# A change to a kernel

A Trainium2 kernel in raw Bass. Each change is traced through the code before it is run; then its result is given, and at the end why.

## The inputs

From the reference program:

~~~python
D_MODEL = 1024
BATCH = 1
SEQ = 512
DEPTH = 2
CTX_LEN = 256
GRID_W = 64
N_BRANCH = 4
BRANCH_W = D_MODEL // N_BRANCH
MLA_HEADS = 4
MLA_NOPE = 64
MLA_ROPE = 32
MLA_V = 64
MLA_Q_LORA = 256
MLA_KV_LORA = 128
ML_HEADS = 4
ML_DH = 64
ML_CONV = 3
ML_CHUNK = 64
GLA_HEADS = 4
GLA_DK = 32
GLA_DV = 64
GLA_RANK = 16
GLA_TAU = 16.0
GLA_CHUNK = 64
DIFF_HEADS = 4
DIFF_DQK = 32
DIFF_DV = 64
ROPE_DIM = 32
ROPE_BASE = 10000.0
Q_BLOCK = 128
N_EXPERTS = 16
EC_CAPACITY = 2
EXPERT_FF = 1408
NEG_BIG = -1e30
EPS = 1e-6
MLA_COLS = (MLA_Q_LORA, MLA_KV_LORA, MLA_ROPE)
ML_COLS = (2 * ML_HEADS * ML_DH, ML_HEADS * ML_DH, ML_HEADS * ML_DH, 2 * ML_HEADS, 2 * ML_HEADS)
GLA_COLS = (GLA_HEADS * GLA_DK, GLA_HEADS * GLA_DK, GLA_HEADS * GLA_DV, GLA_HEADS * GLA_DV, 2 * GLA_RANK)
DIFF_COLS = (DIFF_HEADS * 2 * DIFF_DQK, DIFF_HEADS * 2 * DIFF_DQK, DIFF_HEADS * DIFF_DV)
MIXER_COLS = (sum(MLA_COLS), sum(ML_COLS), sum(GLA_COLS), sum(DIFF_COLS))
N_IN = sum(MIXER_COLS)
~~~

The reference program's inputs, by name, type and shape:

~~~text
x: float32 [1, 512, 1024]
c: float32 [1, 1024]
ctx: float32 [1, 256, 1024]
c_ctx: float32 [1024]
w_ada: float32 [2, 1024, 6144]
b_ada: float32 [2, 6144]
g_mix_pre: float32 [2, 1024]
g_mix_post: float32 [2, 1024]
g_ffn_pre: float32 [2, 1024]
g_ffn_post: float32 [2, 1024]
w_in: float32 [2, 1024, 3024]
g_q_lat: float32 [2, 256]
w_uq: float32 [2, 256, 384]
g_kv_lat: float32 [2, 128]
w_ukv: float32 [2, 128, 512]
w_conv: float32 [2, 3, 512]
b_conv: float32 [2, 512]
b_igate: float32 [2, 2, 4]
b_fgate: float32 [2, 2, 4]
g_mlstm_out: float32 [2, 256]
w_alpha2: float32 [2, 2, 16, 128]
b_alpha: float32 [2, 2, 128]
g_gla_out: float32 [2, 256]
diff_lambda: float32 [2, 4, 32]
g_diff_out: float32 [2, 256]
w_branch: float32 [2, 4, 256, 1024]
w_gate: float32 [2, 1024, 4096]
b_gate: float32 [2, 4096]
w_out: float32 [2, 1024, 1024]
w_router: float32 [2, 1024, 16]
w_e_gate: float32 [2, 16, 1024, 1408]
w_e_up: float32 [2, 16, 1024, 1408]
w_e_down: float32 [2, 16, 1408, 1024]
~~~

## The kernel

This version passes the check below. Parts that the changes do not touch are left out, as marked.

~~~python
import math
from contextlib import ExitStack
import numpy as np
import concourse.bass as bass
from concourse import mybir
F32 = mybir.dt.float32
ALU = mybir.AluOpType
AF = mybir.ActivationFunctionType
AX = mybir.AxisListType
P = 128
D = 1024
KD = D // P
CTX, LAT = 256, 512
T = CTX + LAT
# ... lines 15 to 20 left out
CAP_L, CAP_C = 2 * LAT // NE, 2 * CTX // NE
# ... lines 22 to 24 left out
SLOTS = 3
SLOT = KD * 512
# ... lines 27 to 36 left out
for _L in range(DEPTH):
    for _i, _name in enumerate(layer_pieces(_L)):
# ... lines 39 to 91 left out
        self.eng, self.sems, self.own = eng, sems, own
# ... lines 93 to 102 left out
    def nth(self, name, by=1):
        return self.value(name, by)
# ... lines 105 to 110 left out
def hybrid_layers(nc, I, out, stop=None):
    ctx = ExitStack()
    with ctx:
        def sb(name, cols):
            return ctx.enter_context(nc.sbuf_tensor(name, [P, cols], F32))
# ... lines 116 to 118 left out
        ring = sb("ring", SLOTS * SLOT)
# ... lines 120 to 135 left out
        psum = ctx.enter_context(nc.psum_tensor("psum", [P, 4096], F32))
        banks = [psum[:, i * 512:(i + 1) * 512] for i in range(8)]
# ... lines 138 to 144 left out
        names = ["dve_order", "act_order", "pool_order", "a_done", "a_free", "d_done", "d_free", "x_free", "row_free", "pv_done",
                 "g_done", "g_free", "s_done", "s_free", "t_done", "t_free", "wbr0", "wbr1", "x_saved", "x_back", "ml_stored", "ml_bc0", "ml_bc1", "ml_bc2", "ml_bc3",
# ... lines 147 to 153 left out
        sems = {n: ctx.enter_context(nc.semaphore(n)) for n in names}
        def source(L, name):
            if name[:3] == "ada":
                l, p = divmod(int(name[3:]), PIECES_ADA)
                return 512, I["w_ada"][l, :, 512 * p:512 * (p + 1)]
            if name[:2] == "mg":
                c0 = int(name[2]) * D + int(name[3]) * 512
                return 512, I["w_gate"][L, :, c0:c0 + 512]
            if name[:2] == "wo":
                c0 = int(name[2]) * 512
                return 512, I["w_out"][L, :, c0:c0 + 512]
            i = ("mla0", "ml0", "ml1", "gl0", "gl1", "df0", "df1").index(name)
            c0 = sum(W_IN_SPLIT[:i])
            return W_IN_SPLIT[i], I["w_in"][L, :, c0:c0 + W_IN_SPLIT[i]]
        EXP_W = (512, 512, 512, 512, 384, 384)
        EXP_DOWN = (4, 4, 3)
        def slot(n, w=512, k=KD):
            s = (n % SLOTS) * SLOT
            return ring[:, s:s + k * w].rearrange("p (k n) -> p k n", k=k)
        def run(n, cols):
            s = (n % SLOTS) * SLOT
            return ring[:, s:s + cols]
        w_in = [sems[f"w_in{i}"] for i in range(SLOTS)]
        def landings(n):
            return 16 * (n // SLOTS + 1)
        marks = {}
        rings = {"a": [(0, tuple(range(8)))], "d": [(0, (3, 4, 5))], "g": [(0, (6, 7))], "t": [(0, (6, 7))]}
        def ring_bank(kind, n):
            start, of = [r for r in rings[kind] if r[0] <= n][-1]
            return banks[of[(n - start) % len(of)]]
        def score_bank(maps, i):
            if maps == 2:
# ... lines 186 to 191 stand in the diff
            return list(range(CT if L == DEPTH - 1 else 0, NT))
        def chunks(L):
            return range(CTX if L == DEPTH - 1 else 0, T, 256)
        def unit(L, u):
            n_, r = divmod(u, KD * len(chunks(L)))
            dt, x = divmod(r, len(chunks(L)))
            return n_, dt, chunks(L)[x]
        def branch_units(L):
            return KD * len(chunks(L))
        def ml_quota(L):
            m = (branch_units(L) - ML_GAP - ML_END) // 4
            assert 4 * m + ML_GAP + ML_END == branch_units(L)
            head = [sum(j == k * NT // m for k in range(m)) for j in range(NT)]
            return head * 4
        MG_ROWS = 6
        def xn_first(L):
            return 1 + sum(len(qtiles(l)) + NT for l in range(L))
        ML_GAP, ML_EARLY, ML_END, GL_END, DF_GAP, DF_END = 5, 2, 3, 2, 2, 2
        def gl_quota(L):
            q = [(6, 2, (1, 0, 1, 0, 1, 1)), (4, 2, (1, 0, 1, 0, 1, 1))] if len(chunks(L)) == 3 else \
                [(5, 1, (1, 0, 1, 0)), (3, 1, (1, 0, 1, 0))]
            assert sum(a + b + sum(x) for a, b, x in q) + GL_END == branch_units(L)
            return q
        def item_units(L, i):
            n = branch_units(L)
            return 1 if DF_GAP <= i < n - DF_END else 0
        def area(start, cols):
            assert start + cols <= WORK_W, (start, cols)
            return work[:, start:start + cols]
        def views(spec):
            at, d = 0, {}
            for n, w in spec:
                d[n] = area(at, w)
                at += w
# ... lines 226 to 233 left out
        o = 8 * T
        a_qtm = area(o, NT * 384).rearrange("p (t h c) -> p t h c", t=NT, h=4)
        a_ktm = area(o + NT * 384, NT * 384).rearrange("p (t h c) -> p t h c", t=NT, h=4)
        a_v = area(o + 2 * NT * 384, NT * 256).rearrange("p (t h c) -> p t h c", t=NT, h=4)
        a_kr = area(o + 2 * NT * 384 + NT * 256, NT * 32).rearrange("p (t c) -> p t c", t=NT)
        a_tmp = area(o + 2 * NT * 384 + NT * 256 + NT * 32, 4 * 16 * 16)
        a_P = area(o, 2 * T).rearrange("p (b t) -> p b t", b=2)
        a_PT = area(o + 2 * T, T)
        a_y = area(o + 3 * T, NT * 256).rearrange("p (t c) -> p t c", t=NT)
        a_sc = area(o + 3 * T + NT * 256, NT * 256)
        RAW = 4 * 772
        m_raw = area(0, RAW).rearrange("p (i t) -> p i t", i=4)
        m_W = area(0, 4 * T).rearrange("p (b d t) -> p b d t", b=2, d=2)
        m_qk = area(RAW, 4 * T).rearrange("p (i t) -> p i t", i=4)
        m_v = area(RAW + 4 * T, NT * 4 * 65).rearrange("p (t h c) -> p t h c", t=NT, h=4)
        o = RAW + 4 * T + NT * 260
        m_F = area(o, 2 * T).rearrange("p (d t) -> p d t", d=2)
        m_g = area(o + 2 * T, 2 * T).rearrange("p (d t) -> p d t", d=2)
        m_M = area(o + 4 * T, 2 * T).rearrange("p (d t) -> p d t", d=2)
        o += 6 * T
        m_tmp = area(o, T)
        m_gE = area(o + T, 192)
        m_y = area(o + T + 192, NT * 256).rearrange("p (t c) -> p t c", t=NT)
        m_sc = area(o + T + 192 + NT * 256, NT * 256)
        m_den = small[:, 640:652].rearrange("p (i t) -> p i t", i=2)
        m_bc = [m_sc, area(RAW + 4 * T + NT * 260, 2 * T), area(RAW + 6 * T + NT * 260, 2 * T), area(RAW + 8 * T + NT * 260, 2 * T)]
        m_bc = [x.rearrange("p (d t) -> p d t", d=2) for x in m_bc]
        gI, gF = area(13504, T), area(13504 + T, T)
        g_q, g_k = area(0, T), area(T, T)
        g_lg = area(2 * T, 2 * T).rearrange("p (d t) -> p d t", d=2)
        g_t1, g_t2 = area(4 * T, T), area(5 * T, T)
# ... lines 265 to 271 stand in the diff
        g_y = area(19 * T, NT * 256).rearrange("p (t c) -> p t c", t=NT)
        g_A = (area(21 * T, 512), g_t1[:, 0:512])
        g_sl = area(21 * T + 512, 256)
        g_sc = area(15 * T, NT * 256)
        d_q = area(17 * T, 2 * T).rearrange("p (i t) -> p i t", i=2)
        d_k = area(2 * T, 2 * T).rearrange("p (i t) -> p i t", i=2)
        d_v = area(4 * T, NT * 256).rearrange("p (t h c) -> p t h c", t=NT, h=4)
        d_y = area(6 * T, NT * 256).rearrange("p (t c) -> p t c", t=NT)
        d_sc = area(8 * T, NT * 256)
        d_tm = area(8 * T, NT * 512).rearrange("p (t c) -> p t c", t=NT)
        d_tmp = area(12 * T, 4 * 256)
        d_P = area(12 * T, 4 * T).rearrange("p (b m t) -> p b m t", b=2, m=2)
        d_PT = area(16 * T, T)
        o_y = area(0, NT * D).rearrange("p (t d) -> p t d", t=NT)
        o_junk = area(14 * D, 512)
        o_row = area(14 * D + 512, 2048).rearrange("p (j n) -> p j n", j=2)
        o_diag = area(6 * D, 2048).rearrange("p (j k c) -> p j k c", j=2, k=KD)
        o_x = area(8 * D, NT * D).rearrange("p (t d) -> p t d", t=NT)
        e_xn = area(0, NT * D).rearrange("p (t d) -> p t d", t=NT)
        e_junk = area(6 * D, 1024)
        e_aff = area(6 * D, 96).rearrange("p (t e) -> p t e", t=NT)
        e_pos = area(6 * D + 96, 96).rearrange("p (t e) -> p t e", t=NT)
        e_ys = area(7 * D, 1024)
        e_xs = area(14 * D, KD * CAPS).rearrange("p (k j) -> p k j", k=KD)
        e_hidT = area(14 * D + KD * CAPS, NF * CAPS).rearrange("p (f j) -> p f j", f=NF)
        xr = X.rearrange("p t d -> p (t d)")
        e_affT, e_wk, e_mk, e_cu = (xr[:, i * T:(i + 1) * T] for i in range(4))
        e_sel = xr[:, 0:NT * CAPS].rearrange("p (t j) -> p t j", t=NT)
        e_ta = xr[:, NT * CAPS:NT * (CAPS + 2)].rearrange("p (t c) -> p t c", t=NT)
        e_rows = xr[:, NT * (CAPS + 2):NT * (CAPS + 2) + D]
        e_hid = xr[:, 4 * T:4 * T + FF]
# ... lines 303 to 340 left out
        def _(pe):
            c = Order(pe, sems, None)
            st = {"a": 0, "d": 0, "g": 0, "s": 0, "t": 0, "unit": 0}
            def job(kind):
                n = st[kind]
                start, of = rings[kind][-1]
                if n - start >= len(of):
                    pe.wait_ge(sems[kind + "_free"], n - len(of) + 1)
                st[kind] = n + 1
                return ring_bank(kind, n)
            def ring(kind, of):
                pe.wait_ge(sems[kind + "_free"], st[kind])
                rings[kind].append((st[kind], of))
            def all_free(kind):
                pe.wait_ge(sems[kind + "_free"], st[kind])
# ... lines 356 to 358 left out
            def stir(kind, n):
                start, of = rings[kind][-1]
                if st[kind] - start >= len(of):
                    pe.wait_ge(sems[kind + "_free"], st[kind] - len(of) + 1)
                stir_bank(ring_bank(kind, st[kind]), n)
            def used(n, kind="a"):
                piece_done[n] = (kind + "_done", st[kind])
            def fm(w, c0, M, off, n):
                b = job("a")
# ... lines 368 to 370 left out
            def tm(w, c0, n, t):
                b = job("a")
# ... lines 373 to 375 left out
            def transpose_tiles(kind, src, tiles, rows=P):
                b = job(kind)
                for i, t in enumerate(tiles):
# ... lines 379 to 382 left out
            def norm_transposes(L, xn):
# ... lines 384 to 387 left out
                ring("a", (0, 1, 2))
            def turn_tile(t, xn):
                pe.wait_ge(sems["xn"], c.nth("xn"))
                for kk, kind in enumerate("at"):
                    b = job(kind)
# ... lines 393 to 395 left out
                marks["turned", t] = (st["a"], st["t"])
            def weights(n):
                pe.wait_ge(w_in[n % SLOTS], landings(n))
            def ada_rows(q):
                n = PIECE[0, f"ada{q}"]
                weights(n)
                b = job("a")
                w = slot(n)
                for k in range(KD):
                    at = 32 * (k % 2)
                    ins = pe.matmul(b[at:at + 32, :], s_sc[:, k, :], w[:, k, :], start=(k < 2), stop=(k >= KD - 2))
                ins.then_inc(sems["a_done"], 1)
                used(n)
            def ada_turn(q):
                pe.wait_ge(sems["mrow"], c.nth("mrow"))
                b = job("a")
# ... lines 412 to 415 left out
            def merge_units(L, count):
                for _ in range(count):
                    n_, dt, off = unit(L, st["unit"])
                    st["unit"] += 1
# ... lines 420 to 428 left out
                    b = job("g")
# ... lines 430 to 442 left out
            def mla(L):
# ... lines 444 to 451 left out
                def squares_of(rows, tiles):
                    b = job("a")
# ... lines 454 to 466 left out
                def queries(t):
                    b = job("d")
                    for i in range(2):
                        ins = pe.matmul(b[:, 0:384], a_ql[:, i, t * P:(t + 1) * P], uq[:, i, :], start=(i == 0), stop=(i == 1))
                    ins.then_inc(sems["d_done"], 1)
# ... lines 472 to 474 left out
                b = job("d")
                for t in range(NT):
                    ins = pe.transpose(b[:, t * 32:(t + 1) * 32], a_krf[0:32, t * P:(t + 1) * P], ident[0:32, 0:32])
                ins.then_inc(sems["d_done"], 1)
                for t in first[1:] + [t for t in QT if t < CT]:
                    queries(t)
                for t in range(NT):
                    b = job("a")
# ... lines 483 to 491 left out
                ring("d", (3, 4))
                ring("a", (2, 5))
# ... lines 494 to 498 left out
            def attention(L, items, maps, q, k, p, PT, v):
                def scores(i, it):
                    n = sum(n for _, n in key_pieces(it[1]))
                    if st["s"] >= groups:
                        pe.wait_ge(sems["s_free"], st["s"] - groups + 1)
                    st["s"] += 1
                    b = score_bank(maps, i)
                    for at in range(0, n, 512):
                        ln = min(n - at, 512)
                        for m in range(maps):
                            ins = pe.matmul(b[:, m, at:at + ln], q(it, m), k(it, m, at, ln), start=True, stop=True)
                    ins.then_inc(sems["s_done"], 1)
                def turn(i, it):
# ... lines 512 to 517 left out
                    marks[("T", L, maps, it)] = st["d"]
                def weigh(it):
                    pe.wait_ge(sems["d_free"], st["d"])
                    b = job("d")
# ... lines 522 to 525 left out
                    ins.then_inc(sems["d_done"], 1)
                pe.wait_ge(sems["s_free"], st["s"])
                groups = 3 - maps
                scores(0, items[0])
                if maps == 1:
                    scores(1, items[1])
                for i, it in enumerate(items):
                    if maps == 2:
                        if i + 1 < len(items):
                            scores(i + 1, items[i + 1])
# ... lines 536 to 540 left out
                    if i + 2 < len(items):
                        scores(i + 2, items[i + 2])
# ... lines 543 to 549 left out
                pe.wait_ge(sems["s_free"], st["s"])
                all_free("a")
                all_free("d")
                ring("a", (0, 1, 2))
                ring("d", (3, 4, 5))
            def mlstm(L):
# ... lines 556 to 568 left out
                ring("g", (0, 1, 2))
                merge_units(L, ML_GAP)
                pe.wait_ge(sems["ml_rows"], c.nth("ml_rows"))
                b = job("d")
                for part, src in enumerate((m_g, m_F)):
                    for d in range(2):
                        for t in range(NT):
                            at = part * 96 + (d * NT + t) * 8
                            ins = pe.transpose(b[:, at:at + 8], src[0:8, d, t * P:(t + 1) * P], ident[0:8, 0:8])
                ins.then_inc(sems["d_done"], 1)
                pe.wait_ge(sems["ml_qk"], c.nth("ml_qk"))
                quota = ml_quota(L)
                def products(h, j):
                    hp = (h % 2) * 64
                    for off, n in (QS if j < CT else QS[:1]):
                        b = job("d")
                        pe.matmul(b[:, 0:n], m_qk[hp:hp + 64, 2 + h // 2, j * P:(j + 1) * P],
                                       m_qk[hp:hp + 64, h // 2, off:off + n], start=True, stop=True).then_inc(sems["d_done"], 1)
# ... lines 587 to 600 left out
                            for t in ts:
                                ins = pe.matmul(banks[6 + d][:, t * 65:t * 65 + 65], m_W[:, j % 2, d, t * P:(t + 1) * P],
                                                m_v[:, j, h, :], start=(j == 0 and t == ts[0]),
                                                stop=(j == ml_last(d, t)), skip_group_check=True)
                        ins.then_inc(sems["pv_done"], 1)
                merge_units(L, ML_END)
                finish_transposes(m_y)
                pe.wait_ge(sems["x_free"], c.nth("x_free"))
                ring("g", (6, 7))
            def gla(L):
                n0 = PIECE[L, "gl0"]
                weights(n0)
                w = slot(n0, W_IN_SPLIT[3])
                for off, n in SEG:
                    fm(w, 0, 48, off, n)
                for off, n in QS:
                    fm(w, 48, P, off, n)
                for off, n in SEG:
                    fm(w, 48 + P, P, off, n)
                used(n0)
                weights(n0 + 1)
                w = slot(n0 + 1)
                for t in range(NT):
                    tm(w, 0, 512 if t in QT else 256, t)
                used(n0 + 1)
                all_free("a")
                quota = gl_quota(L)
                wa = pk("w_alpha").rearrange("p (d n) -> p d n", d=2)
                for d in range(2):
                    for off, n in SEG:
# ... lines 631 to 640 stand in the diff
                    pe.wait_ge(sems["d_free"], st["d"])
                    for i in range(11):
                        ch = gla_chunk(d, i)
                        t, r = ch // 2, (ch % 2) * 64
                        b = job("d")
                        pe.matmul(b[:, 0:256], g_ke[r:r + 64, t * P:(t + 1) * P], g_v[r:r + 64, t, :],
                                       start=True, stop=True).then_inc(sems["d_done"], 1)
                        if i == 5:
                            merge_units(L, at_states // 2)
# ... lines 650 to 663 stand in the diff
                        for r in range(2):
                            pe.matmul(b[r * 64:r * 64 + 64, 0:256], g_qd[:, t * P + r * 64:t * P + r * 64 + 64],
                                      g_S[:, 2 * t + r, :], start=True, stop=False, skip_group_check=True)
                        for h in range(4):
                            ins = pe.matmul(b[:, h * 64:h * 64 + 64], g_A[i % 2][:, h * P:(h + 1) * P],
                                            g_v[:, t, h * 64:h * 64 + 64], start=False, stop=True, skip_group_check=True)
# ... lines 670 to 677 stand in the diff
                w = slot(n0)
                for t in range(NT):
                    tm(w, 0, 512, t)
                used(n0)
                weights(n0 + 1)
                w = slot(n0 + 1, 256)
                for t in range(NT):
                    tm(w, 0, 256, t)
                used(n0 + 1)
                merge_units(L, DF_GAP)
                stir("a", 7)
                pe.wait_ge(sems["mla_rope"], c.nth("mla_rope"))
                for i in range(2):
                    for off, n in QS:
                        transpose_tiles("a", lambda t: d_tm[:, t, i * P:(i + 1) * P], seg_tiles(off, n))
                    for off, n in SEG:
                        transpose_tiles("a", lambda t: d_tm[:, t, 256 + i * P:256 + (i + 1) * P], seg_tiles(off, n))
                all_free("a")
                def q(it, m):
                    r = it[0] % 2 * 64 + 32 * m
                    return d_q[r:r + 32, it[0] // 2, it[1] * P:(it[1] + 1) * P]
                def k(it, m, off, n):
                    r = it[0] % 2 * 64 + 32 * m
                    return d_k[r:r + 32, it[0] // 2, off:off + n]
                ring("d", (4, 5))
                attention(L, [(h, t) for h in range(4) for t in QT], 2, q, k, lambda it, b: d_P[:, b, 0, :], d_PT, d_v)
                merge_units(L, DF_END)
                finish_transposes(d_y)
            def merge(L):
                ring("g", (5, 6, 7))
# ... lines 708 to 712 left out
                ring("d", (3, 4, 5))
                st["unit"] = 0
                router = pk("w_router").rearrange("p (k e) -> p k e", k=KD)
                logits = job("d")
                def project(t):
                    for half in range(2):
                        w = slot(PIECE[L, f"wo{half}"])
                        b = job("a")
# ... lines 721 to 723 left out
                def route(t):
# ... lines 725 to 729 left out
                    if t == QT[-1]:
                        ins.then_inc(sems["d_done"], 1)
# ... lines 732 to 734 left out
                for i, t in enumerate(QT):
# ... lines 736 to 749 left out
            def gate_rows(diag):
                for j in range(len(QS)):
                    pe.wait_ge(sems["diag"], c.nth("diag"))
                    for half in range(2):
                        b = job("a")
# ... lines 755 to 757 left out
            def moe(L):
                pe.wait_ge(sems["aff"], c.nth("aff"))
                for off, n in QS:
                    b = job("d")
                    for i, t in enumerate(seg_tiles(off, n)):
                        ins = pe.transpose(b[0:NE, i * P:(i + 1) * P], e_aff[:, t, :], ident)
                    ins.then_inc(sems["d_done"], 1)
                stir("a", 64 if len(QS) == 2 else 44)
                pe.wait_ge(sems["pos"], c.nth("pos"))
                b = job("d")
                for t in QT:
                    ins = pe.transpose(b[:, t * NE:(t + 1) * NE], e_mk[0:NE, t * P:(t + 1) * P], ident[0:NE, 0:NE])
                ins.then_inc(sems["d_done"], 1)
                stir("a", 4)
                pe.wait_ge(sems["a_free"], st["a"])
                pe.wait_ge(sems["d_free"], st["d"])
                pe.wait_ge(sems["t_free"], st["t"])
# ... lines 775 to 793 left out
                def expert(e, last):
# ... lines 795 to 824 left out
                    def down(i):
# ... lines 826 to 830 left out
                        for k in range(kk):
                            f = 4 * i + k
                            at = 4 * i + ((0, 2, 1, 3)[k] if two else k)
                            for half in range(2):
                                lo = 64 * half if two else 0
                                ins = pe.matmul(banks[6 + half][lo:lo + cap, :], e_hidT[:, at, 0:cap], w[:, k, half * 512:half * 512 + 512],
# ... lines 837 to 878 left out
            for L in range(DEPTH):
                SEG, QS, QT = segs(L), segs(L, True), qtiles(L)
# ... lines 881 to 903 left out
            marks["a_total"] = st["a"]
        @block.scalar
        def _(act):
            c = Order(act, sems, "act_order")
            st = {"unit": 0}
            def do(*a, **kw):
                c.seq(act.activation(*a, **kw))
            def copy(dst, src):
                c.seq(act.activation(dst, src, AF.Copy))
            def bank():
                return ring_bank("a", c.n["a_done"] - 1)
            def ada_rows(q):
                act.wait_ge(sems["a_done"], c.nth("a_done"))
                b = bank()
# ... lines 918 to 920 left out
            def ada_turn(q):
                act.wait_ge(sems["a_done"], c.nth("a_done"))
                b = bank()
# ... lines 924 to 928 left out
            def gates(L, count):
                for _ in range(count):
                    n_, dt, off = unit(L, st["unit"])
                    st["unit"] += 1
# ... lines 933 to 942 left out
            def evict_tile(t, s):
                j = 0 if t >= CT else 1
                act.wait_ge(sems["a_done"], c.nth("a_done"))
                b = bank()
# ... lines 947 to 954 left out
            def norm_mod(L, s):
                for k in range(KD):
                    for off, n in SEG:
                        act.wait_ge(sems["a_done"], c.nth("a_done"))
                        b = bank()
# ... lines 960 to 968 left out
            def mla(L):
                def latents(dst, sq, gain, off, n):
                    act.wait_ge(sems["a_done"], c.nth("a_done"))
                    b = bank()
# ... lines 973 to 975 left out
                def roots(i, tiles, width):
                    act.wait_ge(sems["a_done"], c.nth("a_done"))
                    b = bank()
# ... lines 979 to 989 left out
                for off, n in SEG:
                    act.wait_ge(sems["a_done"], c.nth("a_done"))
                    b = bank()
# ... lines 993 to 999 left out
                for t in range(NT):
                    act.wait_ge(sems["a_done"], c.nth("a_done"))
                    b = bank()[:, :].rearrange("p (h c) -> p h c", h=4)
# ... lines 1003 to 1006 left out
                for h in range(4):
                    for off, n in QS:
                        act.wait_ge(sems["a_done"], c.nth("a_done"))
                        b = bank()
                        copy(a_qT[0:96, h, off:off + n], b[0:96, 0:n])
                        act.sem_inc(sems["a_free"], 1)
                    for off, n in SEG:
                        act.wait_ge(sems["a_done"], c.nth("a_done"))
                        b = bank()
# ... lines 1016 to 1019 left out
            def softmax(L, items, maps, p, scale):
                for i, it in enumerate(items):
                    if maps == 1 and L == 0 and i >= 3:
                        ada_step(i - 3)
                    if i >= 2:
                        act.wait_ge(sems["d_done"], marks[("T", L, maps, items[i - 2])])
# ... lines 1026 to 1031 left out
                    act.sem_inc(sems["s_free"], 1)
# ... lines 1033 to 1045 left out
            def mlstm(L):
                for i in range(4):
                    for off, n in (QS if i < 2 else SEG):
                        act.wait_ge(sems["a_done"], c.nth("a_done"))
                        b = bank()
                        at = 1 if off == 0 else 259
                        copy(m_raw[:, i, at:at + n], b[:, 0:n])
                        act.sem_inc(sems["a_free"], 1)
                act.sem_inc(sems["ml_raw"], 1)
                for t in range(NT):
                    act.wait_ge(sems["a_done"], c.nth("a_done"))
                    b = bank()
# ... lines 1058 to 1089 left out
            def gla(L):
                for off, n in SEG:
                    act.wait_ge(sems["a_done"], c.nth("a_done"))
                    b = bank()
# ... lines 1094 to 1096 left out
                for off, n in QS:
                    act.wait_ge(sems["a_done"], c.nth("a_done"))
                    b = bank()
                    copy(g_q[:, off:off + n], b[:, 0:n])
                    act.sem_inc(sems["a_free"], 1)
                for off, n in SEG:
                    act.wait_ge(sems["a_done"], c.nth("a_done"))
                    b = bank()
                    copy(g_k[:, off:off + n], b[:, 0:n])
                    act.sem_inc(sems["a_free"], 1)
                for t in range(NT):
                    act.wait_ge(sems["a_done"], c.nth("a_done"))
                    b = bank()
# ... lines 1110 to 1113 left out
                for d in range(2):
                    for off, n in SEG:
                        act.wait_ge(sems["a_done"], c.nth("a_done"))
                        b = bank()
# ... lines 1118 to 1137 left out
            def diff(L):
# ... lines 1139 to 1141 left out
                for t in range(NT):
                    act.wait_ge(sems["a_done"], c.nth("a_done"))
                    b = bank()
                    copy(d_tm[:, t, :], b[:, :])
                    act.sem_inc(sems["a_free"], 1)
                for t in range(NT):
                    act.wait_ge(sems["a_done"], c.nth("a_done"))
                    b = bank()
# ... lines 1150 to 1153 left out
                for i in range(2):
                    for off, n in QS:
                        act.wait_ge(sems["a_done"], c.nth("a_done"))
                        b = bank()
                        copy(d_q[:, i, off:off + n], b[:, 0:n])
                        act.sem_inc(sems["a_free"], 1)
                    for off, n in SEG:
                        act.wait_ge(sems["a_done"], c.nth("a_done"))
                        b = bank()
# ... lines 1163 to 1166 left out
            def merge(L):
# ... lines 1168 to 1170 left out
                st["unit"] = 0
                for x, t in enumerate(QT):
                    for half in range(2):
                        act.wait_ge(sems["a_done"], c.nth("a_done"))
                        b = bank()
# ... lines 1176 to 1187 left out
            def rows(row):
                for j in range(len(QS)):
                    for half in range(2):
                        act.wait_ge(sems["a_done"], c.nth("a_done"))
                        b = bank()
# ... lines 1193 to 1254 left out
            for L in range(DEPTH):
                SEG, QS, QT = segs(L), segs(L, True), qtiles(L)
# ... lines 1257 to 1281 left out
        def _(dve):
            c = Order(dve, sems, "dve_order")
            st = {"unit": 0}
            S = c.seq
            def bank():
                return ring_bank("d", c.n["d_done"] - 1)
            def tt(o_, a, b, op):
                S(dve.tensor_tensor(o_, a, b, op))
            def ts(o_, a, s1, op0, s2=None, op1=None):
                if op1 is None:
                    S(dve.tensor_scalar(o_, a, s1, None, op0))
                else:
                    S(dve.tensor_scalar(o_, a, s1, s2, op0, op1))
            def copy(o_, a):
                S(dve.tensor_copy(o_, a))
            def stt(o_, a, s, b, op0, op1):
                S(dve.scalar_tensor_tensor(out=o_, in0=a, scalar=s, in1=b, op0=op0, op1=op1))
            def scan(o_, a, b, init, op0, op1):
                S(dve.tensor_tensor_scan(o_, a, b, init, op0, op1))
            def norm_all(xn, src):
# ... lines 1302 to 1305 left out
                S(dve.reciprocal(s_r, s_rt))
# ... lines 1307 to 1309 left out
            def factor(t):
# ... lines 1311 to 1313 left out
                S(dve.reciprocal(s_r[:, t:t + 1], s_rt[:, t:t + 1]))
# ... lines 1315 to 1328 left out
            def diagonals(s, diag):
                for i, (off, n) in enumerate(QS):
# ... lines 1331 to 1338 left out
            def merged(L, count):
                for _ in range(count):
                    n_, dt, off = unit(L, st["unit"])
                    st["unit"] += 1
# ... lines 1343 to 1383 left out
            def attention(L, items, maps, p, PT, y, scale):
                def maxima(i, it):
                    n = sum(n for _, n in key_pieces(it[1]))
                    dve.wait_ge(sems["s_done"], c.nth("s_done"))
                    b = score_bank(maps, i)
                    S(dve.tensor_reduce(s_mx[:, i % 2, 0:maps], b[:, :, 0:n], AX.X, ALU.max))
                    ts(s_nb[:, i % 2, 0:maps], s_mx[:, i % 2, 0:maps], -scale, ALU.mult)
                    dve.sem_inc(sems["att_max"], 1)
                def combine(i, it):
                    n = sum(n for _, n in key_pieces(it[1]))
                    dve.wait_ge(sems["att_p"], c.nth("att_p"))
                    S(dve.reciprocal(s_rs[:, i % 2, 0:maps], s_sum[:, i % 2, 0:maps]))
# ... lines 1396 to 1400 left out
                def turned(it):
                    n = sum(n for _, n in key_pieces(it[1]))
                    for at in range(0, n, 512):
                        ln = min(512, n - at)
                        dve.wait_ge(sems["d_done"], c.nth("d_done"))
                        b = bank()
                        copy(PT[:, at:at + ln], b[:, 0:ln])
                        dve.sem_inc(sems["d_free"], 1)
                def result(i, it):
                    dve.wait_ge(sems["d_done"], c.nth("d_done"))
                    b = bank()
                    o_ = y[:, it[1], it[0] * 64:it[0] * 64 + 64]
                    ts(o_, b[:, 0:64], s_rs[:, i % 2, 0:1], ALU.mult)
                    dve.sem_inc(sems["d_free"], 1)
                maxima(0, items[0])
                combine(0, items[0])
                for i, it in enumerate(items):
# ... lines 1418 to 1425 left out
            def head_norm(y, sc):
# ... lines 1427 to 1431 left out
                S(dve.tensor_reduce(s_hs[:, 0, 0:n], sv, AX.X, ALU.add))
# ... lines 1433 to 1437 left out
                S(dve.reciprocal(s_hs[:, 3, 0:n], s_hs[:, 2, 0:n]))
                tt(yv, yv, s_hs[:, 3, 0:n].unsqueeze(2).to_broadcast([P, n, 64]), ALU.mult)
            def finish(L, br, y, gain, factor=1.0, units=0):
                dve.sem_inc(sems["y_ready"], 1)
                merged(L, units)
                for i in range(2):
                    for off, n in QS:
                        dve.wait_ge(sems["d_done"], c.nth("d_done"))
                        b = bank()
# ... lines 1447 to 1451 left out
                        dve.sem_inc(sems["d_free"], 1)
                dve.sem_inc(sems["branch_done"], 1)
            def mla(L):
                dve.wait_ge(sems["mla_r"], c.nth("mla_r"))
                S(dve.reciprocal(s_lat[:, 0, QT[0]:NT], s_lat[:, 0, QT[0]:NT]))
                def queries(t):
                    dve.wait_ge(sems["d_done"], c.nth("d_done"))
                    b = bank()
                    ts(a_qtm[:, t, :, :], b[:, 0:384].rearrange("p (h c) -> p h c", h=4), s_lat[:, 0, t:t + 1], ALU.mult)
                    dve.sem_inc(sems["d_free"], 1)
# ... lines 1462 to 1465 left out
                S(dve.reciprocal(s_lat[:, 1, :], s_lat[:, 1, :]))
                dve.sem_inc(sems["mla_n"], 1)
                queries(first[0])
                dve.wait_ge(sems["d_done"], c.nth("d_done"))
                b = bank()
                copy(a_kr, b[:, 0:NT * 32].rearrange("p (t c) -> p t c", t=NT))
                dve.sem_inc(sems["d_free"], 1)
# ... lines 1473 to 1486 left out
            def mlstm(L):
                for at, w in ((0, 1), (257, 2), (771, 1)):
                    S(dve.memset(m_raw[:, :, at:at + w], 0.0))
                S(dve.memset(m_v[:, :, :, 64:65], 1.0))
                dve.wait_ge(sems["ml_raw"], c.nth("ml_raw"))
                wc = pk("w_conv").rearrange("p (i j) -> p i j", i=4)
                for i in range(4):
                    for off, n in (QS if i < 2 else SEG):
                        at = 0 if off == 0 else 258
                        tmp = m_tmp[:, 0:n]
                        ts(tmp, m_raw[:, i, at:at + n], wc[:, i, 0:1], ALU.mult, pk("b_conv")[:, i:i + 1], ALU.add)
                        stt(tmp, m_raw[:, i, at + 1:at + 1 + n], wc[:, i, 1:2], tmp, ALU.mult, ALU.add)
                        stt(m_qk[:, i, off:off + n], m_raw[:, i, at + 2:at + 2 + n], wc[:, i, 2:3], tmp, ALU.mult, ALU.add)
# ... lines 1500 to 1507 left out
                for d in range(2):
# ... lines 1509 to 1516 left out
                    for i, (f, x) in enumerate(zip(runs(F_), runs(gF[0:8, :]))):
                        scan(f, one.to_broadcast(list(x.shape)), x, 0.0 if i == 0 else F_[:, 0:1], ALU.mult, ALU.add)
                    tt(g_, gI[0:8, :], F_, ALU.subtract)
                    for i, (m, g) in enumerate(zip(runs(M_), runs(g_))):
# ... lines 1521 to 1525 left out
                dve.wait_ge(sems["d_done"], c.nth("d_done"))
                b = bank()
                copy(m_gE, b[:, 0:192])
                dve.sem_inc(sems["d_free"], 1)
# ... lines 1530 to 1532 left out
                for h in range(4):
                    for j in range(NT):
                        qk = {}
                        for off, n in (QS if j < CT else QS[:1]):
                            dve.wait_ge(sems["d_done"], c.nth("d_done"))
                            qk[1 if off else 0] = bank()
                        dve.wait_ge(sems["ml_mask"], c.nth("ml_mask"))
                        for d in range(2):
                            tiles = ml_tiles(L, d, j)
                            for lat, (lo, hi) in enumerate(((0, CT), (CT, NT))):
# ... lines 1543 to 1545 left out
                                    w = m_W[:, j % 2, d, a:z]
                                    stt(w, qk[lat][:, a - lo * P:z - lo * P], 0.125, w, ALU.mult, ALU.mult)
                        for _ in qk:
                            dve.sem_inc(sems["d_free"], 1)
                        dve.sem_inc(sems["ml_s"], 1)
                        if h + j:
                            merged(L, quota[h * NT + j - 1])
                    dve.wait_ge(sems["pv_done"], (L * 4 + h + 1) * NT)
                    t0, nq = QT[0], len(QT)
                    for d in range(2):
                        acc = banks[6 + d][:, 0:NT * 65].rearrange("p (t c) -> p t c", t=NT)[:, t0:NT, :]
                        e = m_gE[:, 96 + d * 48:96 + d * 48 + 48].rearrange("p (t r) -> p t r", t=NT)[:, t0:NT, 4 * d + h]
                        copy(m_den[:, 1, 0:nq], acc[:, :, 64])
                        stt(m_den[:, 0, 0:nq], m_den[:, 1, 0:nq], -1.0, m_den[:, 1, 0:nq], ALU.mult, ALU.max)
                        tt(m_den[:, 0, 0:nq], m_den[:, 0, 0:nq], e, ALU.max)
                        S(dve.reciprocal(m_den[:, 1, 0:nq], m_den[:, 0, 0:nq]))
                        rb = m_den[:, 1, 0:nq].unsqueeze(2).to_broadcast([P, nq, 64])
                        yv = m_y[:, t0:NT, h * 64:h * 64 + 64]
                        if d == 0:
                            tt(yv, acc[:, :, 0:64], rb, ALU.mult)
                        else:
                            sc = m_tmp[:, 0:nq * 64].rearrange("p (t c) -> p t c", t=nq)
                            tt(sc, acc[:, :, 0:64], rb, ALU.mult)
                            tt(yv, yv, sc, ALU.add)
                    dve.sem_inc(sems["x_free"], 1)
                merged(L, quota[-1])
                head_norm(m_y, m_sc)
                gated(m_y, 1)
                finish(L, 1, m_y, pk("g_ml"), 1.0, ML_END)
            def gated(y, br):
                for t in QT:
# ... lines 1577 to 1583 stand in the diff
                    x = g_lg[:, d, :]
                    ts(x, x, 0.0, ALU.min)
                    tt(x, x, (g_t1, g_t2)[d], ALU.subtract)
                    ts(x, x, 1.0 / 16, ALU.mult)
                merged(L, 2)
                for d in range(2):
                    x = g_lg[:, d, :]
                    xs_ = x if d == 0 else x[:, ::-1]
                    o_ = g_t2 if d == 0 else g_t2[:, ::-1]
                    scan(o_, cc("resets"), xs_, 0.0, ALU.mult, ALU.add)
                    copy(x, g_t2)
                    xc = x.rearrange("p (c l) -> p c l", l=64)
                    end = xc[:, :, 63] if d == 0 else xc[:, :, 0]
                    copy(s_ge[:, d, :], end)
                    t1 = g_t1.rearrange("p (c l) -> p c l", l=64)
                    tt(t1, s_ge[:, d, :].unsqueeze(2).to_broadcast([P, 12, 64]), xc, ALU.subtract)
                    dve.sem_inc(sems["gl_g"], 1)
                    at_start, at_states, at_step = quota[d]
                    dve.wait_ge(sems["gl_e"], c.nth("gl_e"))
                    q0 = QS[-1][0]
# ... lines 1604 to 1611 stand in the diff
                        b = bank()
                        copy(g_ke[:, off:off + n], b[:, 0:n])
                        dve.sem_inc(sems["d_free"], 1)
                    merged(L, at_start - 2 * (d == 0))
                    heads = cc("heads").unsqueeze(2).to_broadcast([P, 4, 64])
                    S(dve.memset(g_S[:, gla_chunk(d, 0), :], 0.0))
                    for i in range(11):
                        a, z = gla_chunk(d, i), gla_chunk(d, i + 1)
                        dve.wait_ge(sems["d_done"], c.nth("d_done"))
                        b = bank()
                        tt(g_sl.rearrange("p (h c) -> p h c", h=4), b[:, 0:256].rearrange("p (h c) -> p h c", h=4), heads, ALU.mult)
                        dve.sem_inc(sems["d_free"], 1)
                        stt(g_S[:, z, :], g_S[:, a, :], s_ge[:, d, a:a + 1], g_sl, ALU.mult, ALU.add)
                        if i == 7:
                            merged(L, at_states // 2)
                    dve.sem_inc(sems["gl_state"], 1)
# ... lines 1628 to 1637 stand in the diff
                        if i + 1 < len(QT):
                            masked(i + 1)
                        merged(L, at_step[i])
                        dve.wait_ge(sems["d_done"], c.nth("d_done"))
                        b = bank()
                        if d == 0:
                            copy(g_y[:, t, :], b[:, 0:256])
                        else:
                            tt(g_y[:, t, :], b[:, 0:256], g_y[:, t, :], ALU.add)
                        dve.sem_inc(sems["d_free"], 1)
                head_norm(g_y, g_sc)
                gated(g_y, 2)
                finish(L, 2, g_y, pk("g_gla"), 1.0, GL_END)
            def diff(L):
                lam0 = 0.8 - 0.6 * math.exp(-0.3 * L)
                lv = pk("lam")
                for i in range(2):
                    tt(s_l[:, 32 * i:32 * i + 32], lv[:, 64 * i:64 * i + 32], lv[:, 64 * i + 32:64 * i + 64], ALU.mult)
                    S(dve.tensor_reduce(s_lam[:, i:i + 1], s_l[:, 32 * i:32 * i + 32], AX.X, ALU.add))
                dve.sem_inc(sems["lam_p"], 1)
                dve.wait_ge(sems["lam_e"], c.nth("lam_e"))
                stt(s_lam[:, 4:5], s_lam[:, 2:3], lam0, s_lam[:, 3:4], ALU.add, ALU.subtract)
                ts(s_lam[:, 5:6], s_lam[:, 4:5], -1.0, ALU.mult)
                dve.wait_ge(sems["mla_tm"], c.nth("mla_tm"))
                for t in range(CT, NT):
                    rope(d_tm[:, t, :].rearrange("p (g c) -> p g c", c=32), t, 16, d_tmp)
                dve.sem_inc(sems["mla_rope"], 1)
                merged(L, DF_GAP)
                attention(L, [(h, t) for h in range(4) for t in QT], 2, lambda b, m: d_P[:, b, m, :], d_PT, d_y, 32 ** -0.5)
                head_norm(d_y, d_sc)
                finish(L, 3, d_y, pk("g_diff"), 1.0 - lam0, DF_END)
            def merge(L):
                diagonals(0, o_diag)
                merged(L, branch_units(L))
                st["unit"] = 0
# ... lines 1673 to 1675 left out
                for i, t in enumerate(QT):
# ... lines 1677 to 1684 left out
            def route(L):
                t0, nq = QT[0], len(QT)
                dve.wait_ge(sems["d_done"], c.nth("d_done"))
                b = bank()
                lg = b[:, t0 * NE:NT * NE].rearrange("p (t e) -> p t e", t=nq)
                S(dve.tensor_reduce(s_soft[:, 0, 0:nq], lg, AX.X, ALU.max))
                a = e_aff[:, t0:NT, :]
                tt(a, lg, s_soft[:, 0, 0:nq].unsqueeze(2).to_broadcast([P, nq, NE]), ALU.subtract)
                dve.sem_inc(sems["d_free"], 1)
                dve.sem_inc(sems["rt_max"], 1)
                dve.wait_ge(sems["rt_exp"], c.nth("rt_exp"))
                S(dve.tensor_reduce(s_soft[:, 0, 0:nq], a, AX.X, ALU.add))
                S(dve.reciprocal(s_soft[:, 1, 0:nq], s_soft[:, 0, 0:nq]))
                tt(a, a, s_soft[:, 1, 0:nq].unsqueeze(2).to_broadcast([P, nq, NE]), ALU.mult)
                dve.sem_inc(sems["aff"], 1)
                for off, n in QS:
                    dve.wait_ge(sems["d_done"], c.nth("d_done"))
                    b = bank()
                    copy(e_affT[0:NE, off:off + n], b[0:NE, 0:n])
                    dve.sem_inc(sems["d_free"], 1)
                for off, n in QS:
# ... lines 1706 to 1708 left out
                    for r in range(cap // 8):
                        S(dve.max(s_top[0:NE, r, :], wk))
                        if r + 1 < cap // 8:
                            S(dve.match_replace(wk, s_top[0:NE, r, :], wk, -1.0))
                    low = s_top[0:NE, cap // 8 - 1, 7:8]
                    ts(mk, v, low, ALU.is_gt)
                    S(dve.tensor_reduce(s_cnt[0:NE, 0:1], mk, AX.X, ALU.add))
# ... lines 1716 to 1724 left out
                dve.wait_ge(sems["d_done"], c.nth("d_done"))
                b = bank()
                copy(e_pos[:, t0:NT, :], b[:, t0 * NE:NT * NE].rearrange("p (t e) -> p t e", t=nq))
                dve.sem_inc(sems["d_free"], 1)
            def moe(L):
                route(L)
                t0, nq = QT[0], len(QT)
                S(dve.memset(e_sel, 0.0))
# ... lines 1733 to 1753 left out
                def tokens():
                    dve.wait_ge(sems["rows_t"], c.nth("rows_t"))
                    for off, n in QS:
                        j, at, cp = (0, 0, CAP_L) if off else (1, CAP_L, CAP_C)
                        for q in range(2):
                            tt(e_xs[:, 4 * q:4 * q + 4, at:at + cp],
                               banks[2 + q][:, 0:4 * cap].rearrange("p (k j) -> p k j", k=4)[:, :, at:at + cp],
                               s_A[:, 1, j, 4 * q:4 * q + 4].unsqueeze(2).to_broadcast([P, 4, cp]), ALU.mult)
                        x = e_xs[:, :, at:at + cp]
# ... lines 1763 to 1825 left out
            S(dve.memset(s_sc, 0.0))
            dve.sem_inc(sems["sc_zero"], 1)
            dve.wait_ge(sems["x_in"], 48)
            S(dve.memset(s_hs, 1.0))
            S(dve.memset(s_ms, 1.0))
            for L in range(DEPTH):
                SEG, QS, QT = segs(L), segs(L, True), qtiles(L)
# ... lines 1833 to 1846 left out
        def _(pool):
            c = Order(pool, sems, "pool_order")
            def moe(L):
# ... lines 1850 to 1855 left out
                for i, t in enumerate(range(t0, NT)):
# ... lines 1857 to 1889 left out
                for i, t in enumerate(range(t0, NT)):
# ... lines 1891 to 1924 left out
        def _(sp):
# ... lines 1926 to 1945 left out
            for L in range(DEPTH):
                for name in layer_pieces(L):
                    stream(L, name)
                    if name == "ml1" and L:
                        for i, t in enumerate(range(CT, NT)):
# ... lines 1951 to 1995 left out
            for i, t in enumerate(range(CT, NT)):
# ... lines 1997 to 2079 left out
    I = {k: np.ascontiguousarray(v) for k, v in inputs.items()}
# ... lines 2081 to 2096 left out
~~~

## The check

Each version is built for the chip and then run in the instruction-level simulator with its race detector on. The run must end, and the outputs must be finite and agree with the reference within bounds. A version can fail by a data race, a semaphore race, a deadlock, NaN or inf, wrong values, a read of memory that it has not written, or a refusal by the build. The simulator fills memory that was never written with NaN and refuses most reads of bytes that still belong to an earlier tile. The race detector takes semaphore waits and drains, with what follows from them, as order. Queue order serves between TensorE's matmuls and transposes, except in the row-tile case below; on another engine it does not order a compute instruction's write after an earlier compute instruction's read, whatever the distance. It also counts as data races, when nothing orders them, two engines on one PSUM bank and 32-partition quadrant, reads included; two matmuls from different row tiles of one tiling mode into one bank and quadrant; and two Pool instructions in which different Q7 cores both read or both write the same 16 partitions, the cores being counted from each operand's start partition. A wait on an engine's compute instruction covers its earlier compute instructions. Most reads of SBUF or PSUM bytes last written under another tensor's name are refused, padding included.

## Change 1, to the kernel above

~~~diff
--- before.py
+++ after.py
@@ -186,6 +186,9 @@
                 return psum[:, 0:2048].rearrange("p (m t) -> p m t", m=2)
             at = (0, 6)[i % 2]
             return psum[:, at * 512:at * 512 + T].unsqueeze(1)
+        def gla_scores(i):
+            at = i % 2 * P
+            return psum[:, 0:2048].rearrange("p (h c) -> p h c", h=4)[:, :, at:at + P]
         def segs(L, queries=False):
             return [(CTX, LAT)] if (L == DEPTH - 1 and queries) else [(CTX, LAT), (0, CTX)]
         def qtiles(L):
@@ -265,7 +268,6 @@
         g_a = area(6 * T, 2 * T).rearrange("p (d t) -> p d t", d=2)
         g_qd = area(6 * T, T)
         g_ki = area(7 * T, T)
-        g_qm = area(8 * T, 4 * T).rearrange("p (h t) -> p h t", h=4)
         g_ke = area(12 * T, T)
         g_v = area(13 * T, NT * 256).rearrange("p (t c) -> p t c", t=NT)
         g_S = area(15 * T, 12 * 256).rearrange("p (c n) -> p c n", c=12)
@@ -631,10 +633,12 @@
                         b = job("a")
                         pe.matmul(b[:, 0:n], wa[0:16, d, :], g_a[0:16, d, off:off + n], start=True, stop=True).then_inc(sems["a_done"], 1)
                 all_free("a")
-                ring("g", (6, 7, 0, 1, 2))
                 for d in range(2):
                     at_start, at_states, at_step = quota[d]
+                    pe.wait_ge(sems["s_free"], st["s"])
+                    ring("g", (6, 7, 0, 1, 2))
                     merge_units(L, at_start)
+                    ring("d", (3, 4, 5))
                     pe.wait_ge(sems["gl_ops"], c.nth("gl_ops"))
                     for off, n in SEG:
                         transpose_tiles("d", lambda t: g_t1[:, t * P:(t + 1) * P], seg_tiles(off, n))
@@ -650,14 +654,22 @@
                     merge_units(L, at_states - at_states // 2)
                     stir("g", 8)
                     pe.wait_ge(sems["gl_state"], c.nth("gl_state"))
-                    def scores(t):
-                        b = job("d")
-                        pe.matmul(b[:, :].rearrange("p (h c) -> p h c", h=4), g_ki[:, t * P:(t + 1) * P],
-                                       g_qm[:, :, t * P:(t + 1) * P], start=True, stop=True).then_inc(sems["d_done"], 1)
-                    scores(QT[0])
+                    ring("g", (6, 7))
+                    ring("d", (4, 5))
+                    def scores(p):
+                        if p > 0:
+                            pe.wait_ge(sems["s_free"], st["s"])
+                        st["s"] += 1
+                        for i, t in enumerate(QT[2 * p:2 * p + 2]):
+                            for h in range(4):
+                                r = slice(32 * h, 32 * h + 32)
+                                ins = pe.matmul(gla_scores(i)[:, h, :], g_ki[r, t * P:(t + 1) * P], g_qd[r, t * P:(t + 1) * P],
+                                                start=True, stop=True)
+                        ins.then_inc(sems["s_done"], 1)
+                    scores(0)
                     for i, t in enumerate(QT):
-                        if i + 1 < len(QT):
-                            scores(QT[i + 1])
+                        if i % 2 == 1 and i + 1 < len(QT):
+                            scores(i // 2 + 1)
                         merge_units(L, at_step[i])
                         pe.wait_ge(sems["gl_att"], c.nth("gl_att"))
                         b = job("d")
@@ -670,8 +682,8 @@
                         ins.then_inc(sems["d_done"], 1)
                 merge_units(L, GL_END)
                 stir("g", 6)
+                ring("d", (3, 4, 5))
                 finish_transposes(g_y)
-                ring("g", (6, 7))
             def diff(L):
                 n0 = PIECE[L, "df0"]
                 weights(n0)
@@ -1577,7 +1589,6 @@
                     tt(y[:, t, :], y[:, t, :], YT[:, br % 2, t // 3, (t % 3) * 256:(t % 3) * 256 + 256], ALU.mult)
             def gla(L):
                 quota = gl_quota(L)
-                S(dve.memset(g_qm, 0.0))
                 dve.wait_ge(sems["gl_in"], c.nth("gl_in"))
                 dve.wait_ge(sems["gl_l"], c.nth("gl_l"))
                 for d in range(2):
@@ -1604,8 +1615,6 @@
                     tt(g_t1, g_t1, g_k, ALU.mult)
                     tt(g_ki, g_t2, g_k, ALU.mult)
                     stt(g_qd[:, q0:T], g_q[:, q0:T], 32 ** -0.5, g_lg[:, d, q0:T], ALU.mult, ALU.mult)
-                    for h in range(4):
-                        copy(g_qm[32 * h:32 * h + 32, h, q0:T], g_qd[32 * h:32 * h + 32, q0:T])
                     dve.sem_inc(sems["gl_ops"], 1)
                     for off, n in SEG:
                         dve.wait_ge(sems["d_done"], c.nth("d_done"))
@@ -1628,10 +1637,11 @@
                     merged(L, at_states - at_states // 2)
                     mask = cc(("m_fwd", "m_bwd")[d]).unsqueeze(1).to_broadcast([P, 4, P])
                     def masked(i):
-                        dve.wait_ge(sems["d_done"], c.nth("d_done"))
-                        b = bank()
-                        tt(g_A[i % 2].rearrange("p (h c) -> p h c", h=4), b[:, :].rearrange("p (h c) -> p h c", h=4), mask, ALU.mult)
-                        dve.sem_inc(sems["d_free"], 1)
+                        if i % 2 == 0:
+                            dve.wait_ge(sems["s_done"], c.nth("s_done"))
+                        tt(g_A[i % 2].rearrange("p (h c) -> p h c", h=4), gla_scores(i), mask, ALU.mult)
+                        if i % 2 == 1:
+                            dve.sem_inc(sems["s_free"], 1)
                         dve.sem_inc(sems["gl_att"], 1)
                     masked(0)
                     for i, t in enumerate(QT):
~~~

### Trace

1. Hunks in order.
- H1: new view `gla_scores(i)` is PSUM columns 0:2048 as [128, 4, 512], cut at `i % 2 * P`. Head h lies in bank h, columns 0:128 (even i) or 128:256 (odd i).
- H2: `g_qm` removed.
- H3 (PE): `ring("g", (6, 7, 0, 1, 2))` moves inside the d loop, behind a new `s_free` wait. `ring("d", (3, 4, 5))` is added after `merge_units(L, at_start)`.
- H4 (PE): rings become g (6, 7) and d (4, 5). `scores(p)` issues 8 matmuls with K=32 into banks 0..3, counted on `s_done`, `s_free` and `st["s"]`.
- H5 (PE): the d ring is restored before `finish_transposes(g_y)`, and the final `ring("g", (6, 7))` is removed.
- H6, H7 (DVE): the memset and the copies of `g_qm` are removed.
- H8 (DVE): `masked(i)` reads `gla_scores(i)`, waits on `s_done` for even i and increments `s_free` for odd i.

2. Legality of the new matmul. lhsT `g_ki[r, ...]` is [32, 128] and rhs `g_qd[r, ...]` is [32, 128], both starting at partition 32h = 0, 32, 64, 96. The output is [128, 128] fp32 at partition 0, 512 bytes inside one bank. The Trainium skill, "TensorE: Matmul & The Clock Gate", says the row tile follows the operands' start partition at 0/32/64/96 and reports a measured four-tile K=32 packing. It also warns that only the LDWEIGHTS move ahead, while matmuls start and end in program order. These operands fit. In DVE, `tt` has one PSUM input (a strided [128, 4, 128] view) and one SBUF mask, which is permitted.

3. Do different row tiles write one bank? Within `scores`, row tile h always writes bank h, for i = 0, i = 1 and every p. Bank h only ever receives row tile 32h, so no two row tiles meet among these matmuls. Earlier writers of banks 0..3 include a jobs, g jobs and d jobs. The state matmuls (`g_ke[r:r + 64, ...]`, K=64) and the transposes use d banks 3, 4, 5. `ring("d", (4, 5))` waits for `d_free >= st["d"]`, which follows `d_done` of all of them, so bank 3 is semaphore-ordered.

4. Banks 0..2 at `scores(0)`. `ring("g", (6, 7))` waits for `g_free >= st["g"]`, so every g job in 0, 1, 2 has been released. The a jobs were released by `all_free("a")`. `stir("g", 8)` writes the next g bank of the five-bank ring, possibly 0..2, before the scores. The body of `stir_bank` is left out. It is a TensorE write followed by TensorE writes in queue order, and each score matmul has `start=True` and overwrites.

5. Can the new ring waits block? At the score point PE has issued at_start + at_states units, 6 + 2 = 8 for d = 0 with three chunks. DVE consumes `merged(L, 2)`, then `at_start - 2` = 4, then `at_states // 2` = 1 at i == 7, then the remaining 1, and only then calls `masked(0)`. The total is 8 before it waits on `s_done`, so `ring("g", (6, 7))` is met. Which engine increments `g_free` is left out. All 11 state jobs are freed inside DVE's loop, so `ring("d", (4, 5))` is met. `ring("d", (3, 4, 5))` after `merge_units(L, at_start)` at d = 1 needs the last result job freed. DVE does that before it begins d = 1, with no dependence on later PE work.

6. Loop for L = 0: QT has 6 tiles, quota `at_step` = (1, 0, 1, 0, 1, 1). Let s0 = `st["s"]` on entry.
- PE `scores(0)`: no wait, st = s0+1, `s_done` reaches s0+1.
- DVE `masked(0)` waits for s0+1 and writes `g_A[0]`. At i=0 it runs `masked(1)`, and `s_free` reaches s0+1. It then runs merged(1) and waits for d result 0.
- PE i=0: one unit, `gl_att` #1, result into bank 4.
- PE i=1: `scores(1)` waits for `s_free >= s0+1`, given at DVE i=0. `s_done` reaches s0+2, then `gl_att` #2, result into bank 5.
- DVE i=1: `masked(2)` waits for s0+2, already issued by PE before result 1. No cycle.
- i=3: `scores(2)` waits for s0+2, from `masked(3)` at DVE i=2.
- i=5: `i + 1 < 6` fails, so there are 3 groups. `masked(5)` brings `s_free` to s0+3.
- L = 1: 4 tiles, `scores(0)` and `scores(1)`, masked 0..3, two increments each way.
The counts balance, and DVE's `c.nth("s_done")` stays aligned with the later attention.

7. PE against DVE on banks 0..3. `s_done` fires on the last matmul of the group, which covers both column halves. DVE reads halves 0 and 1 only after that. The next group writes only after the `s_free` that follows `masked(odd)`. `tt` goes through `S`, whose body is left out. The same `S` then `sem_inc` form carried `d_free` in the replaced lines, and here it follows the read it releases. During this phase g jobs use banks 6, 7 and d jobs use 4, 5, so no other engine touches 0..3. At d = 1 the line `pe.wait_ge(sems["s_free"], st["s"])` precedes the return of 0, 1, 2 to the g ring, and later of bank 3 to the d ring. For d = 1, `scores(0)` needs no wait for the same reason.

8. `start=True` and the written-bits. The Trainium skill, "PSUM — Partial Sum Buffer", says a first matmul clears the bits of the whole bank but keeps the data. The i = 1 matmul clears the bits under columns 0:128, and nothing accumulates there afterwards. DVE reads both halves intact.

9. Write of `g_A[i % 2]` after PE's read. `masked(i+1)` overwrites the buffer read by result job i-1. DVE waited on `d_done` for job i-1 in the previous trip, which closes it. The removed `d_done` wait in `masked` was not needed for this. On the other side, `g_ki` and `g_qd` are rewritten at d = 1 after DVE has waited on the last result's `d_done`, which covers the earlier score matmuls.

10. Values. Formerly `g_qm[:, h]` was zero outside rows 32h:32h+32, so the K=128 product equalled the K=32 product over those rows. The layout [key, h, query] is unchanged. `g_qd[:, q0:T]` is written on all partitions. For L = 1, QT starts at tile 2 (column 256 = q0), so no unwritten column is read. The removed memset and copies carried no waits or increments that another engine uses. The region 8T:12T overlaps `d_tm`, which ACT writes before it is read.

11. Exit. After d = 1 the g ring is already (6, 7), so the removed line changes nothing, and `stir("g", 6)` lands in bank 6 or 7. `ring("d", (3, 4, 5))` waits for the last result's `d_free`, which DVE issues after `masked(last)`, so bank 3 is free. The same wait orders `diff`'s `tm` jobs in a banks 0..2 after the last score read. ACT and DVE look banks up through `ring_bank`, which picks entries by job number. An entry with an equal start supersedes the earlier one on both sides.

12. No fault is shown by the printed lines. The riskiest new access is the row-tiled write into banks 0..3 taken from the g and d rings. It is closed by `ring("g", (6, 7))` and `ring("d", (4, 5))` on entry, and by the `s_free` wait on return. The remaining risk lies in the unprinted `stir_bank` and the shallower g ring. The forecast is a pass.

Verdict before the run: it passes the check (chance of passing: 77 in 100).

### Result

The version passed the check. It also gave the right result on a Trainium2 chip.

## Why change 1 passed

A near version failed with a data race:

~~~text
PsumBankConflict: PSUM bank conflict (core 0): DVE READ(psum) and the earlier PE WRITE(psum) both use PSUM bank 0, partitions 0-31, and nothing orders them: the earlier instruction is PE instruction #1564 and engine DVE is only synchronized with PE instructions through #1563.
Prior Instruction I-2059 :  PE Matmult out=[dt.float32@psum_set+128:[[4096, 128], [1, 128]]] in=[dt.float32@work_set+4736:[[16896, 32], [1, 128]], dt.float32@work_set+5504:[[16896, 32], [1, 128]]] start_tensor_calc=True stop_tensor_calc=True tile_size=(32, 128) tile_position=(0, 0) 
[cut]
~~~

From that version to this one:

~~~diff
--- before.py
+++ after.py
@@ -657,17 +657,18 @@
                     ring("g", (6, 7))
                     ring("d", (4, 5))
-                    def scores(i, t):
-                        if i >= 2:
-                            pe.wait_ge(sems["s_free"], st["s"] - 1)
+                    def scores(p):
+                        if p > 0:
+                            pe.wait_ge(sems["s_free"], st["s"])
                         st["s"] += 1
-                        for h in range(4):
-                            r = slice(32 * h, 32 * h + 32)
-                            ins = pe.matmul(gla_scores(i)[:, h, :], g_ki[r, t * P:(t + 1) * P], g_qd[r, t * P:(t + 1) * P],
-                                            start=True, stop=True)
+                        for i, t in enumerate(QT[2 * p:2 * p + 2]):
+                            for h in range(4):
+                                r = slice(32 * h, 32 * h + 32)
+                                ins = pe.matmul(gla_scores(i)[:, h, :], g_ki[r, t * P:(t + 1) * P], g_qd[r, t * P:(t + 1) * P],
+                                                start=True, stop=True)
                         ins.then_inc(sems["s_done"], 1)
-                    scores(0, QT[0])
+                    scores(0)
                     for i, t in enumerate(QT):
-                        if i + 1 < len(QT):
-                            scores(i + 1, QT[i + 1])
+                        if i % 2 == 1 and i + 1 < len(QT):
+                            scores(i // 2 + 1)
                         merge_units(L, at_step[i])
                         pe.wait_ge(sems["gl_att"], c.nth("gl_att"))
@@ -1637,7 +1638,9 @@
                     mask = cc(("m_fwd", "m_bwd")[d]).unsqueeze(1).to_broadcast([P, 4, P])
                     def masked(i):
-                        dve.wait_ge(sems["s_done"], c.nth("s_done"))
+                        if i % 2 == 0:
+                            dve.wait_ge(sems["s_done"], c.nth("s_done"))
                         tt(g_A[i % 2].rearrange("p (h c) -> p h c", h=4), gla_scores(i), mask, ALU.mult)
-                        dve.sem_inc(sems["s_free"], 1)
+                        if i % 2 == 1:
+                            dve.sem_inc(sems["s_free"], 1)
                         dve.sem_inc(sems["gl_att"], 1)
                     masked(0)
~~~

The tightest place is banks 0..3. `gla_scores(i)` puts head h in bank h and separates tiles only by columns, `at = i % 2 * P`, so even and odd tiles share every bank and quadrant. The Trainium skill, "PSUM — Partial Sum Buffer", states that two engines on one bank and quadrant collide even at different addresses. The check counts this as a race.

The near version treated the halves as a double buffer, with `if i >= 2: pe.wait_ge(sems["s_free"], st["s"] - 1)`. Tile 1's matmuls followed tile 0's with no wait, while DVE's `masked(0)` waited only for tile 0's `s_done`. The message fits this. DVE is synchronized through #1563, and #1564 writes `psum_set+128` at `tile_position=(0, 0)`, which is `gla_scores(1)[:, 0, :]` in bank 0. Its inputs `work_set+4736` and `work_set+5504` are `g_qd` (6T = 4608) and `g_ki` (7T = 5376) at column 128, which is tile 1. The line of the DVE read is cut, but `masked(0)` is the only printed read of these banks that waits for tile 0's `s_done` alone.

In this version `scores(p)` writes both halves and increments `s_done` once, on the eighth matmul. DVE increments `s_free` only `if i % 2 == 1`, after its second read. `pe.wait_ge(sems["s_free"], st["s"])` holds the next pair until then, so PE and DVE take turns on whole banks.

The trace in hindsight. Step 7 decided it: `s_done` covers both halves, and the next pair waits for the `s_free` after the odd read. It did not state the bank-and-quadrant rule behind this. Step 12 ranked the ring handover as riskiest, but the near version broke on the shared halves.

One phrase of step 11 is too strong: the removed `ring("g", (6, 7))` left the set of banks as it was, but it also carried a wait for `g_free >= st["g"]` and restarted the ring at bank 6. Dropping it is safe because `job("g")` waits for `g_free` before it reuses a bank.

Steps 4, 5, 7 and 10 rested on left-out lines (`stir_bank`, the `g_free` increment, `S`, `CT`). The pass settles the doubts about `stir_bank` and the shallower g ring for the checker, and the chip run gave right values.

To carry over. When two PSUM results share a bank and differ only in columns, check that the done and free semaphores hand over the whole bank and quadrant. Every write into it must finish before the other engine's first read, and every read must finish before the next write.
